# A change to a kernel

A Trainium2 kernel in Tile for eight cores. Each change is traced through the code before it is run; then its result is given, and at the end why.

## The inputs

From the reference program:

~~~python
D_MODEL = 1024
BATCH = 1
SEQ = 1024
DEPTH = 2
DEC_BATCH = 1
DEC_SEQ = 512
PAST_LEN = 128
N_META = 16
HEAD_DIM = 64
BLOCK = 128
WINDOW = 128
ROPE_THETA = 10000.0
EPS = 1e-6
NEG_INF = -1e30
A_WIDTH = D_MODEL // 2
A_HEADS = A_WIDTH // HEAD_DIM
A_KV_HEADS = A_HEADS // 4
A_GROUP = A_HEADS // A_KV_HEADS
B_WIDTH = D_MODEL - A_WIDTH
B_VDIM = 2 * HEAD_DIM
B_HEADS = B_WIDTH // B_VDIM
MIX_WIDTH = A_WIDTH + B_WIDTH
A_Q = A_HEADS * HEAD_DIM
A_KV = A_KV_HEADS * HEAD_DIM
B_QK = 2 * B_HEADS * HEAD_DIM
IN_SIZES = (A_Q, A_KV, A_KV, A_WIDTH, B_QK, B_QK, B_WIDTH, B_WIDTH)
IN_WIDTH = A_Q + 2 * A_KV + A_WIDTH + 2 * B_QK + 2 * B_WIDTH
kernel_name = 'hymba_style_window_gqa_diff_attn_encoder'
_drawn_inputs = setup_float32
def setup_float32(seed: int = 0) -> dict:
    key = jax.random.key(0)
    ks = jax.random.split(key, 14)
    f32 = jnp.float32
    return {
        'x_prompt': jax.random.normal(ks[0], (BATCH, SEQ, D_MODEL), f32),
        'x_sample': jax.random.normal(ks[1], (DEC_BATCH, DEC_SEQ, D_MODEL), f32),
        'meta_tokens': jax.random.normal(ks[2], (N_META, D_MODEL), f32),
        'w_in': jax.random.normal(ks[3], (DEPTH, D_MODEL, IN_WIDTH), f32) * D_MODEL ** -0.5,
        'w_out': jax.random.normal(ks[4], (DEPTH, MIX_WIDTH, D_MODEL), f32) * MIX_WIDTH ** -0.5,
        'pre_norm_g': 1.0 + 0.02 * jax.random.normal(ks[5], (DEPTH, D_MODEL), f32),
        'post_norm_g': 1.0 + 0.02 * jax.random.normal(ks[6], (DEPTH, D_MODEL), f32),
        'sink_logits': 0.5 * jax.random.normal(ks[7], (DEPTH, A_HEADS), f32),
        'lambda_q1': 0.1 * jax.random.normal(ks[8], (DEPTH, HEAD_DIM), f32),
        'lambda_k1': 0.1 * jax.random.normal(ks[9], (DEPTH, HEAD_DIM), f32),
        'lambda_q2': 0.1 * jax.random.normal(ks[10], (DEPTH, HEAD_DIM), f32),
        'lambda_k2': 0.1 * jax.random.normal(ks[11], (DEPTH, HEAD_DIM), f32),
        'subln_g': 1.0 + 0.02 * jax.random.normal(ks[12], (DEPTH, B_VDIM), f32),
    }
def setup_float32(seed=0):
    import zlib
    import numpy as np
    out = dict(_drawn_inputs(seed))
    spreads = {}
    factors = {}
    for name, (base, spread) in spreads.items():
        noise = np.random.default_rng([zlib.crc32(name.encode()), seed]).standard_normal(out[name].shape)
        drawn = base * np.exp(spread * noise) if base else spread * noise
        out[name] = __import__('jax').numpy.asarray(drawn.astype(out[name].dtype))
    for name, factor in factors.items():
        out[name] = (out[name] * factor).astype(out[name].dtype)
    return out
def setup_inputs():
    return {k: jnp.asarray(v).astype(jnp.bfloat16) for k, v in setup_float32(0).items()}
~~~

## The kernel

This version passes the check below. Parts that the changes do not touch are left out, as marked.

~~~python
import math
from contextlib import ExitStack
import numpy as np
import ml_dtypes
import concourse.bass as bass
from concourse import mybir
F32 = mybir.dt.float32
BF = mybir.dt.bfloat16
ALU = mybir.AluOpType
ACTF = mybir.ActivationFunctionType
AX = mybir.AxisListType
NC8 = ("core_a", "core_b", "hbm")
GROUPS = [list(range(8))]
EPS = 1e-6
T = 196
LOADSETS = "natural_log_exp_and_others"
def input_shard_spec():
    return {
        "x_prompt": (None, NC8, None),
        "x_sample": (None, NC8, None),
        "meta_tokens": (NC8, None),
        "sink_logits": (None, NC8),
    }
def _tables():
    inv = 1.0 / (10000.0 ** (np.arange(0, 64, 2, dtype=np.float32) / 64))
    out = np.zeros((8, 128, 2, T), np.float32)
    for r in range(8):
        pos = np.concatenate([
            16 + 128 * r + np.arange(128), 16 + 64 * r + np.arange(64),
            2 * r + np.arange(2), 2 * r + np.arange(2)]).astype(np.float32)
        ang = (inv[:, None] * pos[None, :]).astype(np.float32)
        out[r, :, 0] = np.tile(np.cos(ang), (4, 1))
        out[r, :, 1] = np.tile(np.sin(ang), (4, 1))
    return out
def _consts():
    ident = np.eye(128, dtype=np.float32)
    rot = np.zeros((128, 128), np.float32)
    for h in range(2):
        for i in range(32):
            rot[64 * h + 32 + i, 64 * h + i] = -1.0
            rot[64 * h + i, 64 * h + 32 + i] = 1.0
    ones = np.ones((128, 128), np.float32)
    p, f = np.arange(128)[:, None], np.arange(128)[None, :]
    return np.concatenate([ident, rot, ones, np.where(f >= p, 0.0, -1e30), np.where(f <= p, 0.0, -1e30), f >= p, _vmask()], axis=1).astype(ml_dtypes.bfloat16)
def _metamask():
    return np.concatenate([np.where(_vmask()[:, i:i + 1] > 0, 0.0, -1e30) + np.zeros((1, 128)) for i in range(2)], axis=1).astype(ml_dtypes.bfloat16)
def _vmask():
    m = np.zeros((128, 2), np.float32)
    for p in range(128):
        m[p, 0] = 1.0 if p % 16 in (12, 13) else 0.0
        m[p, 1] = 1.0 if p % 16 in (14, 15) else 0.0
    return m
def kernel(tc, ins, outs):
    nc = tc.nc
    tabs = nc.inline_tensor(_tables(), name="ropetab"), nc.inline_tensor(_consts(), name="constmat"), nc.inline_tensor(_metamask(), name="metamask")
    with tc.sbuf_pool(name="flag", bufs=1) as fp:
        flag = fp.tile([1, 1], mybir.dt.int32, name="flag")
        emit(tc, ins, outs, tabs, False, flag)
        n = nc.values_load(flag[0:1, 0:1], min_val=0, max_val=1024)
        with tc.If(n != 1024):
            emit(tc, ins, outs, tabs, True, None)
def emit(tc, ins, outs, tabs, safe, flag):
    tab_d, cst_d, mm_d = tabs
    nc = tc.nc
    V, A, P, G = nc.vector, nc.scalar, nc.tensor, nc.gpsimd
    FS = {"P": 128, "S": 68}
    T0 = {"P": 0, "S": 128}
    SC = 0.125
    def after(d, trig):
        tc.add_manual_dep(
            d.ins, trig.ins.name,
            mybir.DependencyInfo(mybir.DependencyClass.Sync, mybir.DependencyReason.DATA),
            reason="dma order")
    with tc.sbuf_pool(name="const", bufs=1) as cp, \
            tc.sbuf_pool(name="wts", bufs=1) as wp, \
            tc.sbuf_pool(name="act", bufs=1) as ap, \
            tc.sbuf_pool(name="dbl", bufs=2) as dp, \
            tc.psum_pool(name="ps", bufs=1) as pp:
        def big(name):
            return pp.tile([128, 2, 512], F32, name=name, tag="big", bufs=2)
        def acc(name, dt=F32):
            return pp.tile([128, 512 if dt == F32 else 1024], dt, name=name, tag="acc", bufs=3)
        def misc(name, dt=F32):
            return pp.tile([128, 512 if dt == F32 else 1024], dt, name=name, tag="misc", bufs=1)
        A.preload_act_table_set(LOADSETS)
        with tc.manual_schedule():
            def open_collective(l):
                sndk, sndq, K, ra, rb = {}, {}, {}, {}, {}
                for s in "SP":
                    F = FS[s]
                    sndk[s] = dp.tile([128, 8, F], BF, name=f"sndk{s}{l}", tag=f"sndk{s}", bufs=1)
                    sndq[s] = dp.tile([128, 8, F], BF, name=f"sndq{s}{l}", tag=f"sndq{s}", bufs=1)
                    K[s] = dp.tile([128, 8, F], BF, name=f"K{s}{l}", tag=f"K{s}", bufs=1)
                    ra[s] = dp.tile([F, 8, 64], BF, name=f"ra{s}{l}", tag=f"ra{s}", bufs=1)
                    rb[s] = dp.tile([F, 8, 128], BF, name=f"rb{s}{l}", tag=f"rb{s}", bufs=1)
                F = FS["S"]
                sbv = dp.tile([128, 8, F], BF, name=f"sbv{l}", tag="sbv", bufs=1)
                sav = dp.tile([64, 8, F], BF, name=f"sav{l}", tag="sav", bufs=1)
                rbv = dp.tile([128, 8, F], BF, name=f"rbv{l}", tag="rbv", bufs=1)
                rav = dp.tile([64, 8, F], BF, name=f"rav{l}", tag="rav", bufs=1)
                rvP = dp.tile([128, 8, 194], BF, name=f"rvP{l}", tag="rvP", bufs=1)
                shared = [K["S"][:], K["P"][:], rbv[:], rav[:], rvP[:], ra["S"][:], ra["P"][:], rb["S"][:], rb["P"][:]]
                shared += [Q[h, s][64 * (h == "B"):64 * (h == "B") + 64] for h in "AB" for s in "PS"]
                if l == 1 and not safe:
                    shared.append(oka[:])
                cc = stack.enter_context(tc.collective(replica_groups=GROUPS, shared_outs=shared, sems=15 if l == 0 else 14))
                return (sndk, sndq, K, ra, rb, sbv, sav, rbv, rav, rvP), cc
            Q = {(h, s): ap.tile([128, 8, FS[s]], BF, name=f"Q{h}{s}") for h in "AB" for s in "PS"}
            stack = ExitStack()
            oka = ap.tile([128, 8, 1], F32, name="oka")
            opened = [open_collective(0)]
            xa = ap.tile([128, 1024], BF, name="xa", tag="xa")
            xb = ap.tile([68, 1024], BF, name="xb", tag="xb")
            cst = cp.tile([128, 770], BF, name="cst")
            vrow = cp.tile([16, 128], BF, name="vrow")
            vrow2 = cp.tile([18, 128], BF, name="vrow2")
            nc.scalar.dma_start(out=xb[64:66, :], in_=ins["meta_tokens"][:, :])
            nc.scalar.dma_start(out=xb[66:68, :], in_=ins["meta_tokens"][:, :])
            pid = nc.scalar.partition_id()
            tab = cp.tile([128, 2, T], F32, name="tab")
            nc.scalar.dma_start(out=tab[:], in_=tab_d[bass.ds(pid, 1), :, :, :].rearrange("o p a t -> (o p) a t"))
            nc.sync.dma_start(out=xb[0:64, :], in_=ins["x_sample"][0])
            nc.sync.dma_start(out=cst[:], in_=cst_d[:, :])
            nc.sync.dma_start(out=xa[:], in_=ins["x_prompt"][0])
            nc.gpsimd.dma_start(out=vrow[:], in_=ins["pre_norm_g"].rearrange("l (c p) -> (l c) p", p=128))
            masks = cst[:, 384:640].rearrange("p (d t) -> p d t", t=128)
            keep = cst[:, 640:768]
            ident, rot, ones = cst[:, 0:128], cst[:, 128:256], cst[:, 256:384]
            w_in, w_out = ins["w_in"], ins["w_out"]
            w_specs = {"kv": (512, 256), "bk": (1792, 512), "bv": (2304, 512), "aq": (0, 512), "bq": (1280, 512),
                       "ag": (768, 512), "bg": (2816, 512)}
            W = {}
            def load_w(l, nm):
                off, n = w_specs[nm]
                if nm in ("aq", "ag"):
                    W[nm[1], l] = wp.tile([128, 8, 1024], BF, name=f"w_{nm}{l}", tag=f"w_{nm}")
                if nm[1] in "qg":
                    lo = 512 * (nm[0] == "b")
                    t = W[nm[1], l][:, :, lo:lo + 512]
                else:
                    t = wp.tile([128, 8, n], BF, name=f"w_{nm}{l}", tag=f"w_{nm}")
                src = w_in[l].rearrange("(k p) c -> p k c", p=128)
                W[nm, l] = t
                return [nc.sync.dma_start(out=t[:, :, :], in_=src[:, :, off:off + n])]
            def load_wout(l):
                t = wp.tile([128, 8, 1024], BF, name=f"w_out{l}", tag="w_out")
                W["out", l] = t
                src = w_out[l].rearrange("(k p) c -> p k c", p=128)
                return [nc.sync.dma_start(out=t[:, :, 512 * h:512 * h + 512], in_=src[:, :, 512 * h:512 * h + 512]) for h in range(2)]
            for nm in ("kv", "bk", "aq", "bv", "bq"):
                load_w(0, nm)
            nc.gpsimd.dma_start(out=vrow2[0:16, :], in_=ins["post_norm_g"].rearrange("l (c p) -> (l c) p", p=128))
            nc.gpsimd.dma_start(out=vrow2[16:18, :], in_=ins["subln_g"][:, :])
            sinkt = cp.tile([128, 2], BF, name="sinkt")
            nc.gpsimd.dma_start(out=sinkt[:], in_=ins["sink_logits"].rearrange("l o -> (l o)").partition_broadcast(128))
            lamv = cp.tile([128, 4, 128], BF, name="lamv")
            for i, nm in enumerate(("lambda_q1", "lambda_k1", "lambda_q2", "lambda_k2")):
                nc.gpsimd.dma_start(out=lamv[:, i, :], in_=ins[nm].rearrange("l d -> (l d)").partition_broadcast(128))
            if safe:
                mmask = cp.tile([128, 2, 128], BF, name="mmask")
                nc.gpsimd.dma_start(out=mmask[:].rearrange("p s f -> p (s f)"), in_=mm_d[:, :])
                sinkf = cp.tile([128, 2], F32, name="sinkf")
                sink8 = cp.tile([128, 2], F32, name="sink8")
                V.tensor_copy(sinkf[:], sinkt[:])
                V.tensor_scalar(sink8[:], sinkf[:], 8.0, None, ALU.mult)
            pgb = cp.tile([128, 1024], BF, name="pgb")
            nc.gpsimd.dma_start(out=pgb[:], in_=ins["post_norm_g"][1].partition_broadcast(128))
            epst = cp.tile([128, 2], F32, name="epst")
            V.memset(epst[:, 0:1], EPS)
            V.memset(epst[:, 1:2], 1.0)
            vm = cp.tile([128, 2], F32, name="vm")
            V.tensor_copy(vm[:], cst[:, 768:770])
            vec = cp.tile([128, 34], F32, name="vec")
            def vectors(r0, r1):
                pv = misc(f"pvec{r0}", BF)
                n = r1 - r0
                P.transpose(pv[:, 0:n], (vrow2 if r0 else vrow)[:], ident[0:n, 0:n])
                V.tensor_copy(vec[:, r0:r1], pv[:, 0:r1 - r0])
            vectors(0, 16)
            def pre_g(l, c):
                return vec[:, 8 * l + c:8 * l + c + 1]
            def post_g(l, c):
                return vec[:, 16 + 8 * l + c:16 + 8 * l + c + 1]
            VBs = ap.tile([128, 6, 129], BF, name="VBs")
            VAs = ap.tile([128, 6, 65], BF, name="VAs")
            RL = ap.tile([128, 2, 32], F32, name="RL")
            sndv = ap.tile([128, 8, 194], BF, name="sndvP")
            PQ = ap.tile([128, 400], BF, name="PQ")
# ... lines 189 to 197 left out
            PAs = {s: ap.tile([128, FS[s] // 16 if s == "P" else 4, 3, 128], BF, name=f"PA{s}") for s in "PS"}
# ... lines 199 to 201 left out
            def newT(d, nm, s, l, bufs=2):
                d[s] = dp.tile([128, 8, FS[s]], BF, name=f"{nm}{s}{l}", tag=f"{nm}{s}", bufs=bufs)
                return d[s]
            for s, x, n in (("S", xb, 68), ("P", xa, 128)):
                F = FS[s]
# ... lines 207 to 214 left out
                V.tensor_copy(xT[s][:], ptv)
            def rsqrt(out, in_, n, nparts=128, tmp=None):
                t = out if tmp is None else tmp
                A.activation(t, in_, ACTF.Ln, bias=epst[0:nparts, 0:1], scale=1.0 / n)
                A.activation(out, t, ACTF.Exp, scale=-0.5)
            sublns = cp.tile([128, 2], F32, name="sublns")
            lam_init = [0.8 - 0.6 * math.exp(-0.3 * l) for l in range(2)]
            nlam = cp.tile([128, 2], F32, name="nlam")
            es = cp.tile([128, 2], F32, name="es")
            def small_vectors():
                vectors(16, 34)
                for l in range(2):
                    V.tensor_scalar(sublns[:, l:l + 1], vec[:, 32 + l:33 + l], 1.0 - lam_init[l], None, ALU.mult)
                lprod = cp.tile([128, 2, 2, 64], F32, name="lprod")
                V.tensor_tensor(lprod[:].rearrange("p a l d -> p a (l d)"), lamv[:, 0::2, :], lamv[:, 1::2, :], ALU.mult)
                lsum = cp.tile([128, 2, 2], F32, name="lsum")
                V.tensor_reduce(lsum[:].rearrange("p a l -> p (a l)"), lprod[:].rearrange("p a l d -> p (a l) d"), AX.X, ALU.add)
                A.activation(lsum[:], lsum[:], ACTF.Exp)
                V.tensor_tensor(nlam[:], lsum[:, 1, :], lsum[:, 0, :], ALU.subtract)
                for l in range(2):
                    V.tensor_scalar(nlam[:, l:l + 1], nlam[:, l:l + 1], -lam_init[l], None, ALU.add)
            for l in range(2):
                if l == 0:
                    rstd, cs, rtk, ys = {}, {}, {}, {}
                def prenorm(s, l=l):
                    F = FS[s]
# ... lines 241 to 247 left out
                    r = dp.tile([128, n], F32, name=f"rstd{s}{l}", tag=f"rstd{s}", bufs=1)
# ... lines 249 to 251 left out
                    c2 = dp.tile([128, 2, F], BF, name=f"cs{s}{l}", tag=f"cs{s}", bufs=1)
                    V.tensor_tensor(c2[:], tab[:, :, T0[s]:T0[s] + F], rstd[s].unsqueeze(1).to_broadcast([128, 2, F]), ALU.mult)
                    cs[s] = c2
                def proj(out, w, n, s):
                    F = FS[s]
                    for k in range(8):
                        for i in range(n):
                            P.matmul(out[:, i * F:(i + 1) * F], w[:, k, 128 * i:128 * i + 128], hT[s][:, k, :],
                                         start=(k == 0 and i == 0), stop=(k == 7), skip_group_check=True)
                    return out[:, 0:n * F].rearrange("p (i t) -> p i t", t=F)
                def rope(src, n, outf, s, name):
                    F = FS[s]
                    raw = dp.tile([128, 4, F], BF, name=name + "raw", tag="raw" + s)
                    A.activation(raw[:, 0:n, :], src, ACTF.Copy)
                    def fin():
                        t1 = dp.tile([128, 4, F], BF, name=name + "t1", tag="t1" + s)
                        t2 = dp.tile([128, 4, F], BF, name=name + "t2", tag="t2" + s)
                        pr = acc(f"{name}rot")
                        prv = pr[:, 0:n * F].rearrange("p (b t) -> p b t", t=F)
                        P.matmul(prv, rot, raw[:, 0:n, :], start=True, stop=True)
                        V.tensor_tensor(t1[:, 0:n, :], raw[:, 0:n, :], cs[s][:, 0, :].unsqueeze(1).to_broadcast([128, n, F]), ALU.mult)
                        V.tensor_tensor(t2[:, 0:n, :], prv, cs[s][:, 1, :].unsqueeze(1).to_broadcast([128, n, F]), ALU.mult)
                        return outf(t1, t2)
                    return fin
                (sndk, sndq, K, ra, rb, sbv, sav, rbv, rav, rvP), cc = opened.pop() if opened else open_collective(l)
                if True:
                    nsem = [0]
                    def a2a(dst, src, pat="R p S f -> S p R f"):
                        sem = cc.sems[nsem[0]]
                        nsem[0] += 1
                        inc = cc.remote_dma_broadcast_einops(dst, src, remote_sem=sem, rearrange=pat)
                        cc.wait_inc(sem, inc, acquire=[dst])
                        return cc.last_trigger
                    done = {}
                    def stage_kv(s):
                        t = proj(big(f"pkv{s}{l}")[:, 0, :], W["kv", l], 2 if s == "S" else 1, s)
                        F = FS[s]
                        def out_ak(t1, t2):
                            akc = dp.tile([128, F], BF, name=f"akc{s}{l}", tag=f"akc{s}", bufs=1)
                            V.tensor_tensor(akc[:], t1[:, 0, :], t2[:, 0, :], ALU.add)
                            V.tensor_copy(sndk[s][0:64, 0:4, :], akc[0:64, :].unsqueeze(1).to_broadcast([64, 4, F]))
                            V.tensor_copy(sndk[s][0:64, 4:8, :], akc[64:128, :].unsqueeze(1).to_broadcast([64, 4, F]))
                            if s == "S":
                                avc = dp.tile([128, F], BF, name=f"avc{l}", tag="avc", bufs=1)
                                V.tensor_tensor(avc[:], t[:, 1, :], rstd[s], ALU.mult)
                                V.tensor_copy(sav[:, 0:4, :], avc[0:64, :].unsqueeze(1).to_broadcast([64, 4, F]))
                                V.tensor_copy(sav[:, 4:8, :], avc[64:128, :].unsqueeze(1).to_broadcast([64, 4, F]))
                                a2a(rav[:], sav[:])
                        return rope(t[:, 0:1, :], 1, out_ak, s, f"ak{s}{l}")
                    def stage_bk(s):
                        t = proj(big(f"pbk{s}{l}")[:, 0, :], W["bk", l], 4, s)
                        def out_bk(t1, t2):
                            V.tensor_tensor(sndk[s][64:128, 0::2, :], t1[0:64], t2[0:64], ALU.add)
                            done["k", s] = V.tensor_tensor(sndk[s][64:128, 1::2, :], t1[64:128], t2[64:128], ALU.add)
                            a2a(K[s][:], sndk[s][:])
                        return rope(t, 4, out_bk, s, f"bk{s}{l}")
                    def stage_q(s, h):
                        nm = "aq" if h == 0 else "bq"
                        t = proj(big(f"pq{h}{s}{l}")[:, 0, :], W[nm, l], 4, s)
                        def out_q(t1, t2):
                            for e in range(2):
                                r = slice(64 * e, 64 * e + 64)
                                done["q" + str(h), s] = V.tensor_tensor(sndq[s][64 * h:64 * h + 64, e::2, :], t1[r], t2[r], ALU.add)
                            r = slice(64 * h, 64 * h + 64)
                            a2a(Q["AB"[h], s][r], sndq[s][r])
                        return rope(t, 4, out_q, s, f"q{h}{s}{l}")
                    def stage_v(s):
                        t = big(f"pv{s}{l}")
                        F = FS[s]
                        if s == "S":
                            tv = proj(t[:, 0, :], W["bv", l], 4, s)
                        else:
                            for k in range(8):
                                P.matmul(t[:, 1, 0:128], hT[s][:, k, :], W["kv", l][:, k, 128:256], start=(k == 0), stop=(k == 7))
                            for k in range(8):
                                P.matmul(t[:, 0, :], hT[s][:, k, :], W["bv", l][:, k, :], start=(k == 0), stop=(k == 7))
                        def fin():
                            if s == "S":
                                V.tensor_tensor(sbv[:, 0::2, :], tv, rstd[s].unsqueeze(1).to_broadcast([128, 4, F]), ALU.mult)
                                done["v", s] = V.tensor_copy(sbv[:, 1::2, :], sbv[:, 0::2, :])
                                a2a(rbv[:], sbv[:])
                                return
                            sv = sndv[:].rearrange("p (a b) f -> p a b f", b=4)
                            avt = t[:, 1, 0:128].rearrange("p (a d) -> p a d", d=64).unsqueeze(2).to_broadcast([128, 2, 4, 64])
                            A.activation(sv[:, :, :, 129:193], avt, ACTF.Copy, scale=rtk[s])
                            bvt = t[:, 0, :].rearrange("p (a d) -> p a d", d=128)
                            A.activation(sndv[:, 0::2, 0:128], bvt, ACTF.Copy, scale=rtk[s])
                            done["v", s] = V.tensor_copy(sndv[:, 1::2, 0:128], sndv[:, 0::2, 0:128])
                            a2a(rvP[:], sndv[:])
                        return fin
                    gate = {}
                    def stage_gate(s, h):
                        F = FS[s]
                        if h == 0:
                            gate[s] = dp.tile([128, 8, F], BF, name=f"gate{s}{l}", tag=f"gate{s}", bufs=1)
                        t = proj(big(f"pg{h}{s}{l}")[:, 0, :], W["ag" if h == 0 else "bg", l], 4, s)
                        F = FS[s]
                        def fin():
                            z = dp.tile([128, 4, F], BF, name=f"z{s}{l}{h}", tag="z" + s)
                            e = dp.tile([128, 4, F], F32, name=f"e{s}{l}{h}", tag="e" + s, bufs=1)
                            V.tensor_tensor(z[:], t, rstd[s].unsqueeze(1).to_broadcast([128, 4, F]), ALU.mult)
                            V.tensor_scalar(e[:], z[:], -40.0, None, ALU.max)
                            A.activation(e[:], e[:], ACTF.Exp, scale=-1.0)
                            A.activation(e[:], e[:], ACTF.Ln, bias=epst[:, 1:2])
                            sg = dp.tile([128, 4, F], BF, name=f"sg{s}{l}{h}", tag="sg" + s)
                            A.activation(sg[:], e[:], ACTF.Exp, scale=-1.0)
                            def fin2():
                                V.tensor_tensor(gate[s][:, 4 * h:4 * h + 4, :], sg[:], z[:], ALU.mult)
                            return fin2
                        return fin
                    Kx = ap.tile([128, 640], BF, name=f"Kx{l}", tag="Kx")
                    rvx = ap.tile([128, 640], BF, name=f"rvx{l}", tag="rvx")
                    rax = ap.tile([64, 640], BF, name=f"rax{l}", tag="rax")
                    def unpack(dst, src, n):
                        V.tensor_copy(dst[:, 0:512].rearrange("p (r t) -> p r t", t=64), src[0:n, :, 0:64])
                        V.tensor_copy(dst[:, 512:640].rearrange("p (r t) -> p r t", t=16), src[0:n, :, 52:68])
# ... lines 368 to 384 left out
                    NB = {"P": 8, "S": 4}
                    def ksrc(s, j):
                        if j == NB[s]:
                            return Kx[:, 512:640]
                        return K["P"][:, j, :] if s == "P" else Kx[:, 128 * j:128 * j + 128]
                    def vsrc(h, s, j):
                        t = VAs if h == "A" else VBs
                        if j == NB[s]:
                            return t[:, 4 + (s == "S"), :]
                        if s == "S":
                            return t[:, j, :]
                        return rvP[:, j, 129:194] if h == "A" else rvP[:, j, 0:129]
                    def qsrc(h, s, b0, b1):
                        q = Q[h, s]
                        return q[:, b0:b1, :] if s == "P" else q[:, 2 * b0:2 * b1, 0:64]
                    rls = RL[:, l, :]
                    so = {}
                    def put(s, half, dst0, dst1, src, rl, n):
                        d = src.shape[-1]
                        rlb = rl.unsqueeze(2).to_broadcast([128, n, d])
                        t = so[half, s]
                        if s == "P":
                            m = V.tensor_tensor(t[:, dst0:dst1, :], src, rlb, ALU.mult)
                        else:
                            V.tensor_tensor(t[:, 2 * dst0:2 * dst1:2, :], src[0:64], rlb[0:64], ALU.mult)
                            m = V.tensor_tensor(t[:, 2 * dst0 + 1:2 * dst1:2, :], src[64:128], rlb[64:128], ALU.mult)
                        done["o" + half, s] = m
                    def send_o(s, half):
                        dst = (ra if half == "A" else rb)[s]
                        return a2a(dst[0:128 if s == "P" else 64], so[half, s][:])
# ... lines 415 to 428 left out
                    def meta_scores(out, h, s, b):
                        mk = mmask[:, int(s == "S"), :].unsqueeze(1).to_broadcast([128, 4, 128])
                        P.matmul(out, ident, mk, start=True, stop=False, skip_group_check=True)
                        P.matmul(out, ksrc(s, NB[s]), qsrc(h, s, b, b + 4), start=False, stop=True, skip_group_check=True)
                    def maxima(h, s):
                        nb = NB[s]
                        mx = dp.tile([128, 8, 128], BF, name=f"mx{h}{s}{l}", tag="yn", bufs=1)
# ... lines 436 to 443 left out
                        mq = dp.tile([128, 8], F32, name=f"mq{h}{s}{l}", tag="mq")
                        V.tensor_reduce(mq[:, 0:nb], ptv[:, 0:nb, :], AX.X, ALU.max)
                        mb = dp.tile([128, 8], BF, name=f"mb{h}{s}{l}", tag="mb")
# ... lines 447 to 449 left out
                        MB[h, s] = ap.tile([128, 8, 128], BF, name=f"MB{h}{s}{l}", tag="yP")
                        V.tensor_scalar(MB[h, s][:, 0:nb, :], mb[:, 0:nb].unsqueeze(2).to_broadcast([128, nb, 128]), -1.0, None, ALU.mult)
                        if h == "A":
                            esq[s] = dp.tile([128, 8], F32, name=f"esq{s}{l}", tag="esq")
                            A.activation(esq[s][:, 0:nb], mb[:, 0:nb], ACTF.Exp, scale=-SC, bias=sinkf[:, l:l + 1])
                    def submax(out, h, s, b):
                        if safe:
                            P.matmul(out, MB[h, s][:, b, :], ident, start=False, stop=True, skip_group_check=True)
                    def steps_A(s):
                        nb = NB[s]
                        ro = 0 if s == "P" else 8
                        so["A", s] = dp.tile([128 if s == "P" else 64, 8, 64], BF, name=f"soA{s}{l}", tag=f"soA{s}", bufs=1)
                        PA = PAs[s]
                        PAm = ap.tile([128, nb * 128], BF, name=f"PAm{s}{l}", tag=f"PAm{s}")
                        ng = nb // 4
                        accs, first = {}, {}
                        def av(b):
                            return accs[b // 4][:, 65 * (b % 4):65 * (b % 4) + 65]
                        def mm(b, lhs, rhs, stop):
                            g = b // 4
                            if g not in accs:
                                accs[g] = acc(f"oa{l}{s}{g}")
                            m = P.matmul(av(b), lhs, rhs, start=g not in first, stop=stop, skip_group_check=True)
                            first.setdefault(g, m)
# ... lines 474 to 487 left out
                        def outputs(j0):
                            for j in (j0, j0 + 1):
                                for b in range(max(j - 1, 0), min(j + 2, nb)):
                                    mm(b, PA[:, j, b - j + 1, :], vsrc("A", s, j), False)
                        def scores_m():
                            t = big(f"sam{l}{s}")
                            for h in range(ng):
                                if safe:
                                    meta_scores(t[:, h, :], "A", s, 4 * h)
                                else:
                                    P.matmul(t[:, h, :], ksrc(s, nb), qsrc("A", s, 4 * h, 4 * h + 4), start=True, stop=True)
                                for i in range(4):
                                    submax(t[:, h, 128 * i:128 * i + 128], "A", s, 4 * h + i)
                            A.activation(PAm[:], t[:, 0:ng, :].rearrange("p a t -> p (a t)"), ACTF.Exp, scale=SC)
# ... lines 502 to 515 left out
                    def steps_B(s):
                        nb = NB[s]
                        ro = 12 if s == "P" else 20
                        so["B", s] = dp.tile([128 if s == "P" else 64, 8, 128], BF, name=f"soB{s}{l}", tag=f"sndq{s}" if s == "P" else "soBS", bufs=1)
                        ntile = (nb + 2) // 3
                        accs, first, pbs = {}, {}, {}
                        def scores(j):
# ... lines 523 to 532 left out
                            pb = dp.tile([128, 1024], BF, name=f"pb{l}{s}{j}", tag="pb", bufs=3)
# ... lines 534 to 551 left out
                    def pipeline(steps, extra={}):
                        for i in range(len(steps) + 2):
                            if i < len(steps):
                                steps[i][0]()
                            if i in extra:
                                extra[i]()
                            if i >= 2:
                                steps[i - 2][1]()
                    def step_metas():
                        groups = []
                        esm = es if not safe else dp.tile([16, 4], F32, name="esm", tag="esm")
                        def safe_scores():
                            mxm = dp.tile([128, 4, 16], BF, name="mxm", tag="mxm")
                            V.memset(mxm[:], -1e30)
                            mbm = dp.tile([16, 4], BF, name="mbm", tag="mbm")
                            MBm = dp.tile([16, 4, 128], BF, name="MBm", tag="MBm")
                            for p in range(2):
# ... lines 569 to 590 left out
                                if p == 0:
# ... lines 592 to 595 left out
                                    mqm = dp.tile([16, 4], F32, name="mqm", tag="mqm")
# ... lines 597 to 620 left out
                        def outputs():
                            sma = ap.tile([16, 2, 64], BF, name="sma")
                            smb = ap.tile([16, 2, 128], BF, name="smb")
# ... lines 624 to 646 left out
                    def owner_diff(s):
                        n = FS[s] if (l == 0 or s == "P") else 64
                        b = rb[s]
                        dd = dp.tile([128, 4, 128], F32, name=f"dd{l}{s}", tag="dd", bufs=1)
                        V.scalar_tensor_tensor(dd[0:n], b[0:n, 1::2, :], nlam[0:n, l:l + 1], b[0:n, 0::2, :], ALU.mult, ALU.add)
                        dsq = dp.tile([128, 4, 128], F32, name=f"dsq{l}{s}", tag="dsq", bufs=1)
                        A.activation(dsq[0:n], dd[0:n], ACTF.Square)
                        dss = dp.tile([128, 4], F32, name=f"dss{l}{s}", tag="dss")
                        V.tensor_reduce(dss[0:n], dsq[0:n], AX.X, ALU.add)
                        rsqrt(dss[0:n], dss[0:n], 128, n)
                        dn = dp.tile([128, 4, 128], BF, name=f"dn{l}{s}", tag="dn")
                        V.tensor_tensor(dn[0:n], dd[0:n], dss[0:n].unsqueeze(2).to_broadcast([n, 4, 128]), ALU.mult)
                        ow[s] = dn
                    def owner_T(s):
                        n = FS[s] if (l == 0 or s == "P") else 64
                        og[s] = dp.tile([128, 8, FS[s]], BF, name=f"og{s}{l}", tag=f"og{s}", bufs=1)
                        pt = misc(f"pt{s}{l}", BF)
                        ptv = pt[:].rearrange("p (c t) -> p c t", t=128)
                        a2 = ra[s][0:n].rearrange("p r d -> p (r d)")
                        for c in range(4):
                            P.transpose(ptv[:, c, 0:n], a2[:, 128 * c:128 * c + 128], ident[0:n, 0:n])
                        for c in range(4):
                            P.transpose(ptv[:, 4 + c, 0:n], ow[s][0:n, c, :], ident[0:n, 0:n])
                        def fin():
                            V.tensor_tensor(og[s][:, 0:4, 0:n], ptv[:, 0:4, 0:n], gate[s][:, 0:4, 0:n], ALU.mult)
                            V.scalar_tensor_tensor(og[s][:, 4:8, 0:n], ptv[:, 4:8, 0:n], sublns[:, l:l + 1], gate[s][:, 4:8, 0:n], ALU.mult, ALU.mult)
                        return fin
                    def out0(s, hook={}):
                        F = FS[s] if l == 0 else 64
                        wo = W["out", l]
                        sq2 = dp.tile([128, 8, F], BF, name=f"sqo{s}{l}", tag=f"sq{s}", bufs=1)
                        pog = dp.tile([128, 8, F], BF, name=f"pog{s}{l}", tag=f"pog{s}", bufs=1)
# ... lines 679 to 689 left out
                        def fin1(l=l):
                            pso = misc(f"pso{s}{l}")
                            for c in range(8):
                                P.matmul(pso[:, 0:F], ones, sq2[:, c, :], start=(c == 0), stop=(c == 7))
                            rs2f = dp.tile([128, F], F32, name=f"rs2f{s}{l}", tag=f"rs2f{s}", bufs=1)
                            rs2 = dp.tile([128, F], BF, name=f"rs2{s}{l}", tag=f"rs2{s}", bufs=1)
                            rsqrt(rs2[:], pso[:, 0:F], 1024, tmp=rs2f[:])
                            return lambda: fin2(l, rs2)
                        def fin2(l, rs2):
                            xo, x1 = xT[s], newT(xT, "xT", s, l + 1)
                            if l == 0:
                                newT(hT, "hT", s, 1), newT(sq, "sq", s, 1, 1)
                            for h in range(2):
                                cs4 = slice(4 * h, 4 * h + 4)
                                V.tensor_tensor(pog[:, cs4, :], pog[:, cs4, :], rs2[:].unsqueeze(1).to_broadcast([128, 4, F]), ALU.mult)
                                V.tensor_tensor(x1[:, cs4, 0:F], pog[:, cs4, :], xo[:, cs4, 0:F], ALU.add)
                                if l == 0:
                                    A.activation(sq[s][:, cs4, :], x1[:, cs4, :], ACTF.Square)
                                    for c in range(4 * h, 4 * h + 4):
                                        V.tensor_scalar(hT[s][:, c, :], x1[:, c, :], pre_g(1, c), None, ALU.mult)
                        return fin1
                    x1s = {}
                    def to_tokens(dst, s):
                        n = 128 if s == "P" else 64
                        pt = acc("x1t" + s, BF)
                        for c in range(8):
                            P.transpose(pt[0:n, 128 * c:128 * c + 128], xT[s][:, c, 0:n], ident)
                        A.activation(dst[:], pt[0:n, :], ACTF.Copy)
                    def out1(s, hook={}):
                        n = 128 if s == "P" else 64
                        wo = W["out", 1]
                        ys[s] = ap.tile([n, 1024], BF, name="y" + s)
                        t = big(f"py{s}")
                        for k in range(8):
                            if k in hook:
                                hook[k]()
                            for h in range(2):
                                P.matmul(t[0:n, h, :], og[s][:, k, 0:n], wo[:, k, 512 * h:512 * h + 512], start=(k == 0), stop=(k == 7))
                        jk = dp.tile([128, 1024], BF, name=f"jk{s}", tag="pb", bufs=3)
                        yss = dp.tile([128, 1], F32, name=f"yss{s}", tag="yss")
                        tv = t[0:n].rearrange("p a b -> p (a b)")
                        A.activation(jk[0:n], tv, ACTF.Square, accum_out=yss[0:n])
                        rsqrt(yss[0:n], yss[0:n], 1024, n)
                        yn = dp.tile([128, 1024], BF, name=f"yn{s}", tag="yn", bufs=1)
                        V.scalar_tensor_tensor(yn[0:n], tv, yss[0:n], pgb[0:n], ALU.mult, ALU.mult)
                        V.tensor_tensor(ys[s][:], yn[0:n], x1s[s][:], ALU.add)
                    def run(items):
                        pend = []
                        for it in list(items) + [None] * 3:
                            new = [it() if it else None]
                            pend = [f for f in [g() for g in pend] + new if callable(f)]
                    def k_(f, *a):
                        return lambda: f(*a)
                    def with_loads(f, args, key, *loads):
                        def go():
                            g = f(*args)
                            def h():
                                r = g()
                                for nm in loads:
                                    for d in (load_wout(l) if nm == "out" else load_w(l, nm)):
                                        after(d, done[key])
                                return r
                            return h
                        return go
                    attn = steps_A("S") + steps_B("S")
                    if l == 0:
                        prenorm("S"), prenorm("P")
                        def opS():
                            unpack(Kx, K["S"], 128)
                            operands_S()
                            A.activation(es[:], sinkt[:], ACTF.Exp)
# ... lines 761 to 763 left out
                        def loads1():
                            for nm in ("kv", "bk", "aq"):
                                after(load_w(1, nm)[0], done["oB", "S"])
                        attn += steps_A("P") + step_metas() + steps_B("P")
                        pend = []
                        def gates_a():
                            pend.append(stage_gate("S", 0))
                            pend.append(stage_gate("P", 0))
                            flush()
                        def flush():
                            pend[:] = [f for f in [g() for g in pend] if callable(f)]
                        pipeline(attn, {1: gates_a, 3: flush, 10: loads1, 14: small_vectors, 21: lambda: owner_diff("S")})
                        for nm in ("bv", "bq"):
                            after(load_w(1, nm)[0], done["oB", "P"])
# ... lines 778 to 784 left out
                        o()
                        fS = out0("S", {4: lambda: (owner_diff("P"), h())})
                        oP = owner_T("P")
                        oP()
# ... lines 789 to 791 left out
                    else:
# ... lines 793 to 795 left out
                        def q0P():
                            g = stage_q("P", 0)
                            def fin():
                                g()
                                unpack(Kx, K["S"], 128)
                            return fin
                        run([k_(stage_kv, "P"), k_(stage_bk, "P"), q0P, k_(stage_v, "P"),
                             k_(stage_q, "P", 1), operands_S])
                        def loads1():
                            for d in load_wout(1):
                                after(d, done["oB", "S"])
                        x1s["P"] = ap.tile([128, 1024], BF, name="x1P", tag="xa")
                        attn += steps_A("P") + steps_B("P")
                        pend = []
                        def gates_S():
                            pend.append(stage_gate("S", 0))
                            pend.append(stage_gate("S", 1))
                            flush()
                        def flush():
                            pend[:] = [f for f in [g() for g in pend] if callable(f)]
                        pipeline(attn, {8: gates_S, 9: flush, 10: lambda: (flush(), loads1()), 12: lambda: to_tokens(x1s["P"], "P"), 19: lambda: owner_diff("S")})
                        f, h = stage_gate("P", 0), stage_gate("P", 1)
                        o = owner_T("S")
                        o()
                        f, h = f(), h()
                        fS = out0("S", {4: lambda: (owner_diff("P"), f(), h())})
                        oP = owner_T("P")
                        oP()
                        fS = fS()
                        fS()
                        ys["S"] = ap.tile([64, 1024], BF, name="yS", tag="xb")
                        out1("P", {5: lambda: to_tokens(ys["S"], "S")})
                    if l == 1 and not safe:
                        ok = ap.tile([128, 2, 32], F32, name="ok")
                        V.tensor_scalar(ok[:], RL[:], 1e-25, None, ALU.is_gt)
                        V.scalar_tensor_tensor(ok[:], RL[:], 1e25, ok[:], ALU.is_lt, ALU.mult)
                        okm = ap.tile([128, 1], F32, name="okm")
                        V.tensor_reduce(okm[:], ok[:].rearrange("p l c -> p (l c)"), AX.X, ALU.min)
                        sem = cc.sems[nsem[0]]
                        inc = cc.remote_dma_broadcast_einops(oka[:], okm[:], remote_sem=sem, repeat="R p f -> S p R f")
                        cc.wait_inc(sem, inc, acquire=[oka[:]])
                        okb = ap.tile([128, 8], BF, name="okb")
                        V.tensor_copy(okb[:], oka[:, :, 0])
                        pf = misc("pflag")
                        P.matmul(pf[:, 0:8], ones, okb[:], start=True, stop=True)
                        pr = ap.tile([1, 1], F32, name="flagf")
                        V.tensor_reduce(pr[:], pf[0:1, 0:8], AX.X, ALU.add)
                        V.tensor_copy(flag[:], pr[:])
                stack.close()
            ea = wp.tile([128, 8, 1024], BF, name="ea", tag="w_aq")
            eb = wp.tile([64, 8, 1024], BF, name="eb", tag="w_ag")
            with tc.collective(replica_groups=GROUPS, shared_outs=[ea[:], eb[:]], sems=2) as cc:
                inc = cc.remote_dma_broadcast_einops(eb[:], ys["S"][:], remote_sem=cc.sems[1], repeat="R p f -> S p R f")
                cc.wait_inc(cc.sems[1], inc, acquire=[eb[:]])
                inc = cc.remote_dma_broadcast_einops(ea[:], ys["P"][:], remote_sem=cc.sems[0], repeat="R p f -> S p R f")
                cc.wait_inc(cc.sems[0], inc, acquire=[ea[:]])
            nc.scalar.dma_start(out=outs[1][0].rearrange("(r p) d -> p r d", p=64), in_=eb[:])
            nc.sync.dma_start(out=outs[0][0].rearrange("(r p) d -> p r d", p=128), in_=ea[:])
~~~

## The check

Each version is built for the chip and then run in the instruction-level simulator with its race detector on. The run must end, and the outputs must be finite and agree with the reference within bounds. A version can fail by a data race, a semaphore race, a deadlock, NaN or inf, wrong values, a read of memory that it has not written, or a refusal by the build. The simulator fills memory that was never written with NaN and refuses most reads of bytes that still belong to an earlier tile. Tile gives a tile its slot at its first write; tiles of one tag take their slots in the order in which the code first writes them, while other ready work may be reordered; a deadlock over slots is found when the kernel is built. The race detector takes semaphore waits and drains, with what follows from them, as order. Queue order serves between TensorE's matmuls and transposes, except in the row-tile case below; on another engine it does not order a compute instruction's write after an earlier compute instruction's read, whatever the distance. It also counts as data races, when nothing orders them, two engines on one PSUM bank and 32-partition quadrant, reads included; two matmuls from different row tiles of one tiling mode into one bank and quadrant; and two Pool instructions in which different Q7 cores both read or both write the same 16 partitions, the cores being counted from each operand's start partition. A wait on an engine's compute instruction covers its earlier compute instructions. Most reads of SBUF or PSUM bytes last written under another tensor's name are refused, padding included.

## Change 1, to the kernel above

~~~diff
--- before.py
+++ after.py
@@ -4,6 +4,7 @@
 import ml_dtypes
 import concourse.bass as bass
 from concourse import mybir
+from concourse.libnrt import PhysicalAddress, get_dma_mask_from_physical, logical_to_physical_core_id
 F32 = mybir.dt.float32
 BF = mybir.dt.bfloat16
 ALU = mybir.AluOpType
@@ -84,6 +85,43 @@
             return pp.tile([128, 512 if dt == F32 else 1024], dt, name=name, tag="misc", bufs=1)
         A.preload_act_table_set(LOADSETS)
         with tc.manual_schedule():
+            ends = {}
+            def open_gather():
+                ends["P"] = wp.tile([128, 8, 1024], BF, name="ea", tag="w_aq")
+                ends["S"] = wp.tile([64, 8, 1024], BF, name="eb", tag="w_ag") if safe else wp.tile([128, 4, 1024], BF, name="eb", tag="w_bk")
+                shared = [ends["P"][:], ends["S"][:]] + ([] if safe else [oka[:]])
+                return stack.enter_context(tc.collective(replica_groups=GROUPS, shared_outs=shared, sems=4))
+            def gather(cc, i, src, dst, whole):
+                if safe:
+                    inc = cc.remote_dma_broadcast_einops(whole, src, remote_sem=cc.sems[i], repeat="R p f -> S p R f")
+                    cc.wait_inc(cc.sems[i], inc, acquire=[whole])
+                    return
+                for arm in tc.SwitchCoreId([mybir.EngineType.Pool], n=512):
+                    rank = arm.logical % 8
+                    first = arm.logical - rank
+                    phys = [logical_to_physical_core_id(first + r, arm.node_id_4, trn_type="TRN2") for r in range(8)]
+                    masks_ = [get_dma_mask_from_physical(p, phys[0]) for p in phys]
+                    pa = PhysicalAddress.from_phys(phys[0], node_id=arm.node_id_4)
+                    assert pa.rid == arm.pa.rid and phys[rank] == int(arm) % 128
+                    cc.remote_dma(dst(rank), src, remote_sem=cc.sems[i], pid=pa.pnc, routing_id=arm.pa.rid, dma_engine_mask=masks_[rank])
+                    if rank == 0:
+                        cc.wait_inc(cc.sems[i], sum(bin(m).count("1") for m in masks_), acquire=[whole])
+            def check(cc):
+                ok = ap.tile([128, 2, 32], F32, name="ok")
+                V.tensor_scalar(ok[:], RL[:], 1e-25, None, ALU.is_gt)
+                V.scalar_tensor_tensor(ok[:], RL[:], 1e25, ok[:], ALU.is_lt, ALU.mult)
+                okm = ap.tile([128, 1], F32, name="okm")
+                V.tensor_reduce(okm[:], ok[:].rearrange("p l c -> p (l c)"), AX.X, ALU.min)
+                inc = cc.remote_dma_broadcast_einops(oka[:], okm[:], remote_sem=cc.sems[3], repeat="R p f -> S p R f")
+                cc.wait_inc(cc.sems[3], inc, acquire=[oka[:]])
+            def count():
+                okb = ap.tile([128, 8], BF, name="okb")
+                V.tensor_copy(okb[:], oka[:, :, 0])
+                pf = misc("pflag")
+                P.matmul(pf[:, 0:8], ones, okb[:], start=True, stop=True)
+                pr = ap.tile([1, 1], F32, name="flagf")
+                V.tensor_reduce(pr[:], pf[0:1, 0:8], AX.X, ALU.add)
+                V.tensor_copy(flag[:], pr[:])
             def open_collective(l):
                 sndk, sndq, K, ra, rb = {}, {}, {}, {}, {}
                 for s in "SP":
@@ -101,9 +139,7 @@
                 rvP = dp.tile([128, 8, 194], BF, name=f"rvP{l}", tag="rvP", bufs=1)
                 shared = [K["S"][:], K["P"][:], rbv[:], rav[:], rvP[:], ra["S"][:], ra["P"][:], rb["S"][:], rb["P"][:]]
                 shared += [Q[h, s][64 * (h == "B"):64 * (h == "B") + 64] for h in "AB" for s in "PS"]
-                if l == 1 and not safe:
-                    shared.append(oka[:])
-                cc = stack.enter_context(tc.collective(replica_groups=GROUPS, shared_outs=shared, sems=15 if l == 0 else 14))
+                cc = stack.enter_context(tc.collective(replica_groups=GROUPS, shared_outs=shared, sems=15 if l == 0 else 13))
                 return (sndk, sndq, K, ra, rb, sbv, sav, rbv, rav, rvP), cc
             Q = {(h, s): ap.tile([128, 8, FS[s]], BF, name=f"Q{h}{s}") for h in "AB" for s in "PS"}
             stack = ExitStack()
@@ -725,6 +761,10 @@
                                 hook[k]()
                             for h in range(2):
                                 P.matmul(t[0:n, h, :], og[s][:, k, 0:n], wo[:, k, 512 * h:512 * h + 512], start=(k == 0), stop=(k == 7))
+                        def fin():
+                            norm_out(s, t, n)
+                        return fin
+                    def norm_out(s, t, n):
                         jk = dp.tile([128, 1024], BF, name=f"jk{s}", tag="pb", bufs=3)
                         yss = dp.tile([128, 1], F32, name=f"yss{s}", tag="yss")
                         tv = t[0:n].rearrange("p a b -> p (a b)")
@@ -814,6 +854,8 @@
                         def flush():
                             pend[:] = [f for f in [g() for g in pend] if callable(f)]
                         pipeline(attn, {8: gates_S, 9: flush, 10: lambda: (flush(), loads1()), 12: lambda: to_tokens(x1s["P"], "P"), 19: lambda: owner_diff("S")})
+                        stack.close()
+                        cc = open_gather()
                         f, h = stage_gate("P", 0), stage_gate("P", 1)
                         o = owner_T("S")
                         o()
@@ -824,30 +866,20 @@
                         fS = fS()
                         fS()
                         ys["S"] = ap.tile([64, 1024], BF, name="yS", tag="xb")
-                        out1("P", {5: lambda: to_tokens(ys["S"], "S")})
-                    if l == 1 and not safe:
-                        ok = ap.tile([128, 2, 32], F32, name="ok")
-                        V.tensor_scalar(ok[:], RL[:], 1e-25, None, ALU.is_gt)
-                        V.scalar_tensor_tensor(ok[:], RL[:], 1e25, ok[:], ALU.is_lt, ALU.mult)
-                        okm = ap.tile([128, 1], F32, name="okm")
-                        V.tensor_reduce(okm[:], ok[:].rearrange("p l c -> p (l c)"), AX.X, ALU.min)
-                        sem = cc.sems[nsem[0]]
-                        inc = cc.remote_dma_broadcast_einops(oka[:], okm[:], remote_sem=sem, repeat="R p f -> S p R f")
-                        cc.wait_inc(sem, inc, acquire=[oka[:]])
-                        okb = ap.tile([128, 8], BF, name="okb")
-                        V.tensor_copy(okb[:], oka[:, :, 0])
-                        pf = misc("pflag")
-                        P.matmul(pf[:, 0:8], ones, okb[:], start=True, stop=True)
-                        pr = ap.tile([1, 1], F32, name="flagf")
-                        V.tensor_reduce(pr[:], pf[0:1, 0:8], AX.X, ALU.add)
-                        V.tensor_copy(flag[:], pr[:])
+                        py = out1("P", {5: lambda: to_tokens(ys["S"], "S")})
+                        if not safe:
+                            check(cc)
+                        eb = ends["S"]
+                        if safe:
+                            gather(cc, 1, ys["S"][:], None, eb[:])
+                        else:
+                            gather(cc, 1, ys["S"][:], lambda r: eb[64 * (r % 2):64 * (r % 2) + 64, r // 2, :], eb[:])
+                        py()
+                        ea = ends["P"]
+                        gather(cc, 0, ys["P"][:], lambda r: ea[:, r, :], ea[:])
+                        if not safe:
+                            count()
                 stack.close()
-            ea = wp.tile([128, 8, 1024], BF, name="ea", tag="w_aq")
-            eb = wp.tile([64, 8, 1024], BF, name="eb", tag="w_ag")
-            with tc.collective(replica_groups=GROUPS, shared_outs=[ea[:], eb[:]], sems=2) as cc:
-                inc = cc.remote_dma_broadcast_einops(eb[:], ys["S"][:], remote_sem=cc.sems[1], repeat="R p f -> S p R f")
-                cc.wait_inc(cc.sems[1], inc, acquire=[eb[:]])
-                inc = cc.remote_dma_broadcast_einops(ea[:], ys["P"][:], remote_sem=cc.sems[0], repeat="R p f -> S p R f")
-                cc.wait_inc(cc.sems[0], inc, acquire=[ea[:]])
-            nc.scalar.dma_start(out=outs[1][0].rearrange("(r p) d -> p r d", p=64), in_=eb[:])
-            nc.sync.dma_start(out=outs[0][0].rearrange("(r p) d -> p r d", p=128), in_=ea[:])
+            stack.close()
+            nc.scalar.dma_start(out=outs[1][0].rearrange("(r p) d -> p r d", p=64) if safe else outs[1][0].rearrange("(a q) d -> q a d", q=128), in_=ends["S"][:])
+            nc.sync.dma_start(out=outs[0][0].rearrange("(r p) d -> p r d", p=128), in_=ends["P"][:])
~~~

### Trace

1. The hunks, in order.
 - Import: adds `PhysicalAddress`, `get_dma_mask_from_physical` and `logical_to_physical_core_id`.
 - New helpers. `open_gather` makes `ends["P"]` (tag w_aq), `ends["S"]` (w_bk, or w_ag when safe) and a collective with 4 semaphores. `gather`, `check` and `count` are also new.
 - `open_collective`: drops `oka` from `shared`. The layer-1 semaphores go from 14 to 13.
 - `out1`: splits after the matmuls and returns `fin`, which calls `norm_out`.
 - Layer 1: after `pipeline`, adds `stack.close()` and `cc = open_gather()`.
 - End of layer 1: `py`, `check`, gather of S, `py()`, gather of P, `count`.
 - Tail: the broadcast collective goes away. The stores read `ends`, and the S store has a new row pattern when not safe.

2. Semaphores of the layer-1 collective. `a2a` takes one per call: rav (1), K for S and P (2), Q (4), rbv and rvP (2), `send_o` for two halves and two streams (4). That is 13, indices 0 to 12. The old 14th served `oka`, which now uses index 3 of the gather's collective. Layer 0's 15 leaves room for two sends in the meta steps (partly left out). 13 agrees with the printed calls.

3. Does closing the layer-1 collective early cut off a send? The `send_o` calls lie in the steps that `pipeline` runs, as far as printed (steps_A and steps_B are partly left out). After the close come gates, `owner_T`, `out0`, `owner_diff("P")` and `out1`, none of which calls `a2a` in its printed lines. `owner_diff("P")` reads `rb["P"]`, whose `wait_inc(..., acquire=[dst])` came inside `pipeline`. The loop's `stack.close()` then closes the gather, and the one outside the loop finds an empty stack.

4. Slots of the new tiles. `ends["P"]` is 8*1024*2 = 16 KiB per partition, the size of W["q", 1] in w_aq. The last reader of that tile is `stage_q("P", 1)`, before attention. `ends["S"]` when not safe is 4*1024*2 = 8 KiB, the size of a w_bk tile [128, 8, 512], last read by `stage_bk("P")`. When safe it is 16 KiB in w_ag, and W["g", 1] is still read by `stage_gate("P", 0)` and `stage_gate("P", 1)`, which the code writes after `open_gather`.
 Can that deadlock? The gate matmuls need hT, the weights and big slots, and no printed operand comes from the gather. They are ready work that may run while the new tile waits for its slot. On the printed lines no cycle closes, though where the collective takes the slot of a shared output is not shown.

5. `out1` split. `py = out1("P", ...)` leaves t in one of the two big slots. `check`, the S gather and `to_tokens` use no big tile, and `norm_out` receives `s, t, n`. The hook at k = 5 writes `ys["S"]` from xT S, which `fS()` completed. `ys["P"]` is created inside `out1` and written in `norm_out` before the P gather. `count` takes misc, bufs 1, after its earlier users. All of this closes.

6. `check` and `count`. `RL` has its last writer in the attention steps (partly left out), before the close. `okm` [128, 1] is broadcast into `oka` [128, 8, 1] on semaphore 3, with a `wait_inc` on every core and before `okb` is copied from it. `oka` is in `shared` when not safe. Every core thus forms its own flag, and a good run gives 8*128 = 1024.

7. Layout of the gathered data.
 - S, rank 0: partitions 0 to 63, column block 0. Rank 3: partitions 64 to 127, block 1. Rank 7: partitions 64 to 127, block 3.
 - The store maps "(a q) d -> q a d" with q = 128. Rank 3, row p sits at q = 64 + p, a = 1, output row 192 + p = 64*3 + p. Correct.
 - P: `ea[:, r, :]` goes to rows 128r + p. Correct.

8. Which core receives? The loop `for arm in tc.SwitchCoreId(...)` gives each core its own arm.
 - For logical core 0: rank 0, first 0, phys[0] is the group's first core, `pid=pa.pnc`, destination `dst(0)`.
 - For core 3: rank 3, first still 0, and `pa = PhysicalAddress.from_phys(phys[0], ...)` is again core 0. Its mask is `masks_[3]` and it writes slot 3.
 - For core 7: the same target, slot 7.
 Every core makes one `remote_dma`, always to rank 0. No arm targets ranks 1 to 7. The removed `remote_dma_broadcast_einops` with "R p f -> S p R f" filled `ea` and `eb` on every core.

9. Waits. `if rank == 0:` guards `cc.wait_inc(..., acquire=[whole])`, with the sum of bits of the eight masks. Rank r raises semaphore i with the engines of `masks_[r]`, so the total matches if each engine in a mask posts one increment. The Trainium skill describes a DMA's semaphore as counting one increment per participating engine, which fits. On ranks 1 to 7 semaphore i is neither raised nor awaited, so no wait hangs there.

10. Who reads the buffers on ranks 1 to 7? The two tail stores stand outside any core switch: `nc.scalar.dma_start(..., in_=ends["S"][:])` and `nc.sync.dma_start(..., in_=ends["P"][:])`. Core 5 executes them too.
 On core 5, are the bytes of `ends["P"]` written under that name? The only writer of this tile is `cc.remote_dma`, and step 8 shows core 5 gets none. Its slot last held W["q", 1], written by `load_w(1, "aq")` and `load_w(1, "bq")`. The slot of `ends["S"]` likewise last held W["bk", 1].

11. Could another line cover it? The safe emission broadcasts to all cores, but only under `tc.If(n != 1024)`, in its own pools, and after these stores. The `acquire` in the rank-0 arm may satisfy the build's tracking, since all arms are traced, but at run time cores 1 to 7 do not execute it. So seven cores store weights of an earlier tile as outputs. The check refuses most reads of bytes last written under another tensor's name. Without that refusal those cores would output finite weight values.

12. Weighing. Semaphore counts, output rows, `out1`'s deferred half and the flag close. The w_ag slot in the safe emission is a possible deadlock, not shown. The unguarded stores on cores 1 to 7 follow from the printed lines on every schedule. The forecast is a refused read of an earlier tile's bytes at the tail stores. What remains open is whether the check runs and follows the seven other cores' stores, or only takes rank 0's outputs, in which case the version would pass.

Verdict before the run: it reads memory that it has not written, or goes out of bounds (chance of passing: 36 in 100).

### Result

The version read memory that it had not written, or went out of bounds.

~~~text
concourse.bass_interp.WorkerFailure: Worker process crashed during simulation: 2 (exit code 1), 3 (exit code 1), 4 (exit code 1), 5 (exit code 1), 7 (exit code 1), 8 (exit code 1)
Worker 2 raised RuntimeError: Attempt to read data for sbuf tensor eb_2361 (id: 245) accessed memory that's potentially conflicting with
- w_bk1_888 (line 177, id: 115)
(The other workers' errors are in this exception's `raised`, and on stderr.)
~~~

## Trying a fix

Steps 8 and 10 found this fault. The message is worker 2's refused read of `eb_2361` (id 245), whose w_bk slot still holds `w_bk1_888` (id 115). Every arm sends to `phys[0]`, while every core stores. All cores therefore need the gather; `ea` has the same slip.

~~~diff
--- before.py
+++ after.py
@@ -89,22 +89,10 @@
             def open_gather():
                 ends["P"] = wp.tile([128, 8, 1024], BF, name="ea", tag="w_aq")
-                ends["S"] = wp.tile([64, 8, 1024], BF, name="eb", tag="w_ag") if safe else wp.tile([128, 4, 1024], BF, name="eb", tag="w_bk")
+                ends["S"] = wp.tile([64, 8, 1024], BF, name="eb", tag="w_ag")
                 shared = [ends["P"][:], ends["S"][:]] + ([] if safe else [oka[:]])
                 return stack.enter_context(tc.collective(replica_groups=GROUPS, shared_outs=shared, sems=4))
-            def gather(cc, i, src, dst, whole):
-                if safe:
-                    inc = cc.remote_dma_broadcast_einops(whole, src, remote_sem=cc.sems[i], repeat="R p f -> S p R f")
-                    cc.wait_inc(cc.sems[i], inc, acquire=[whole])
-                    return
-                for arm in tc.SwitchCoreId([mybir.EngineType.Pool], n=512):
-                    rank = arm.logical % 8
-                    first = arm.logical - rank
-                    phys = [logical_to_physical_core_id(first + r, arm.node_id_4, trn_type="TRN2") for r in range(8)]
-                    masks_ = [get_dma_mask_from_physical(p, phys[0]) for p in phys]
-                    pa = PhysicalAddress.from_phys(phys[0], node_id=arm.node_id_4)
-                    assert pa.rid == arm.pa.rid and phys[rank] == int(arm) % 128
-                    cc.remote_dma(dst(rank), src, remote_sem=cc.sems[i], pid=pa.pnc, routing_id=arm.pa.rid, dma_engine_mask=masks_[rank])
-                    if rank == 0:
-                        cc.wait_inc(cc.sems[i], sum(bin(m).count("1") for m in masks_), acquire=[whole])
+            def gather(cc, i, src, whole):
+                inc = cc.remote_dma_broadcast_einops(whole, src, remote_sem=cc.sems[i], repeat="R p f -> S p R f")
+                cc.wait_inc(cc.sems[i], inc, acquire=[whole])
             def check(cc):
                 ok = ap.tile([128, 2, 32], F32, name="ok")
@@ -871,15 +859,12 @@
                             check(cc)
                         eb = ends["S"]
-                        if safe:
-                            gather(cc, 1, ys["S"][:], None, eb[:])
-                        else:
-                            gather(cc, 1, ys["S"][:], lambda r: eb[64 * (r % 2):64 * (r % 2) + 64, r // 2, :], eb[:])
+                        gather(cc, 1, ys["S"][:], eb[:])
                         py()
                         ea = ends["P"]
-                        gather(cc, 0, ys["P"][:], lambda r: ea[:, r, :], ea[:])
+                        gather(cc, 0, ys["P"][:], ea[:])
                         if not safe:
                             count()
                 stack.close()
             stack.close()
-            nc.scalar.dma_start(out=outs[1][0].rearrange("(r p) d -> p r d", p=64) if safe else outs[1][0].rearrange("(a q) d -> q a d", q=128), in_=ends["S"][:])
+            nc.scalar.dma_start(out=outs[1][0].rearrange("(r p) d -> p r d", p=64), in_=ends["S"][:])
             nc.sync.dma_start(out=outs[0][0].rearrange("(r p) d -> p r d", p=128), in_=ends["P"][:])
~~~

Each broadcast fills all eight blocks of `eb` and `ea` on every core, and 16 increments order the tail stores after them. The early opening, the split `out1` and the early flag exchange stay. `eb` now takes 16 KiB in w_ag, where `stage_gate("P", ...)` still reads weights after the opening. The safe emission has this form and was built, so no larger slot or slot deadlock is expected; a race hidden by the first fault remains possible. Chance of passing: 77 in 100.

The patched version passed the check.

The run confirms that filling both buffers on every core closes the refused read, without a slot deadlock or a reported race; the patched version was not run on a chip. The patch cures the fault but gives up the send to one core and the 8 KiB layout of `eb` in w_bk. Storing only on rank 0, inside its arm of the switch after `wait_inc`, is another place to mend; it serves only if the other cores' outputs are not used.

## Why change 1 failed

The rule, that most reads of bytes last written under another tensor's name are refused, is the check's own. Before the change the broadcast "R p f -> S p R f" filled both buffers on every core, so stores on all cores were sound. Without that refusal, by the code, seven cores would store weight bytes as outputs. Whether such a core's output is then used is not printed, and no chip run was made.

The trace in hindsight. Step 10 decided it, on the single target found in step 8.

One statement in step 9 is false: that on ranks 1 to 7 semaphore i is neither raised nor awaited. As called here, `cc.wait_inc` declares a count and is itself no wait, and a dependent after the switch, as the tail stores were, waits for the largest count over the arms; the join pads the other arms up to it. So the stores on ranks 1 to 7 waited for a padded count that stood for no data. The step's conclusion, that no wait hangs there, holds.

The first result settles the doubt in step 12: the check does run the other cores and follows their reads. The slot doubt in step 4 did not come true when both emissions were built. The patched version also puts `eb` in w_ag in the emission that runs first, and passes.

The patched version drops the sum behind step 9's guess about how many increments each mask posts. Steps 3 and 6 rested partly on left-out lines.

To carry over. When an all-core broadcast becomes a send to one core, check that every later read of the destination, the final stores included, runs only on the core that receives it, or on a core that has written those bytes in another way.
